# A change to a kernel

A Trainium2 kernel in Tile for eight cores. Each change is traced through the code before it is run; then its result is given, and at the end why.

## The reference

~~~python
import jax, jax.numpy as jnp
from jax import lax
import numpy as np
D_MODEL = 1024
BATCH = 1
SEQ = 512
DEPTH = 2
N_MIXERS = 2
N_A = (DEPTH + 1) // 2
N_B = DEPTH // 2
D_FF = 2816
LRU_WIDTH = D_MODEL
LRU_HEADS = 16
LRU_HEAD_DIM = LRU_WIDTH // LRU_HEADS
LRU_C = 8.0
CONV_WIDTH = 4
SG_WIDTH = D_MODEL
SG_HEADS = 8
SG_HEAD_DIM = SG_WIDTH // SG_HEADS
CHUNK = 128
NORM_EPS = 1e-6
kernel_name = "hybrid_rglru_chunked_gmlp_macaron"
def rms_norm(x, g):
    xf = x.astype(jnp.float32)
    y = xf * lax.rsqrt(jnp.mean(xf * xf, axis=-1, keepdims=True) + NORM_EPS)
    return (y * g.astype(jnp.float32)).astype(x.dtype)
def swiglu(x, w_in, w_out):
    g, u = jnp.split(x @ w_in, 2, axis=-1)
    return (jax.nn.silu(g) * u) @ w_out
def causal_depthwise_conv(x, w, b):
    k_width = w.shape[0]
    s = x.shape[1]
    xp = jnp.pad(x, ((0, 0), (k_width - 1, 0), (0, 0)))
    out = b + xp[:, 0:s] * w[0]
    for k in range(1, k_width):
        out = out + xp[:, k:k + s] * w[k]
    return out
def block_diag_linear(x, w, b):
    bsz, s, _ = x.shape
    h, dh, _ = w.shape
    xh = x.reshape(bsz, s, h, dh)
    return (jnp.einsum('bshi,hij->bshj', xh, w) + b).reshape(bsz, s, h * dh)
def rg_lru(x, w_a, b_a, w_x, b_x, lam):
    f32 = jnp.float32
    xf = x.astype(f32)
    gate_a = jax.nn.sigmoid(block_diag_linear(xf, w_a.astype(f32), b_a.astype(f32)))
    gate_x = jax.nn.sigmoid(block_diag_linear(xf, w_x.astype(f32), b_x.astype(f32)))
    log_a = -LRU_C * gate_a * jax.nn.softplus(-lam.astype(f32))
    a = jnp.exp(log_a)
    mult = jnp.sqrt(-jnp.expm1(2.0 * log_a))
    bx = xf * gate_x * mult
    def combine(left, right):
        a_l, b_l = left
        a_r, b_r = right
        return a_l * a_r, a_r * b_l + b_r
    _, h = lax.associative_scan(combine, (a, bx), axis=1)
    return h.astype(x.dtype)
def recurrent_mixer(x, w_in, conv_w, conv_b, gate_a_w, gate_a_b, gate_x_w, gate_x_b, lam, w_out):
    y, r = jnp.split(x @ w_in, 2, axis=-1)
    y = jax.nn.gelu(y)
    r = causal_depthwise_conv(r, conv_w, conv_b)
    h = rg_lru(r, gate_a_w, gate_a_b, gate_x_w, gate_x_b, lam)
    return (y * h) @ w_out
def spatial_gating_mixer(x, w_in, v_norm, w_s, b_s, w_out):
    bsz, s, _ = x.shape
    u, v = jnp.split(jax.nn.gelu(x @ w_in), 2, axis=-1)
    v = rms_norm(v, v_norm)
    h, p, _ = w_s.shape
    c = v.shape[-1] // h
    vc = v.reshape(bsz, s // p, p, h, c)
    causal = jnp.tril(jnp.ones((p, p), dtype=bool))
    ws = jnp.where(causal[None], w_s, jnp.zeros_like(w_s))
    sg = jnp.einsum('hpq,bnqhc->bnphc', ws, vc) + b_s.T[:, :, None]
    sg = sg.reshape(bsz, s, h * c)
    return (u * sg) @ w_out
def setup_float32(seed: int = 0) -> dict:
    key = jax.random.key(0)
    ks = jax.random.split(key, 32)
    f32 = jnp.float32
    def nrm(k, shape, fan_in):
        return jax.random.normal(k, shape, f32) * (fan_in ** -0.5)
    def gain(k, shape):
        return 1.0 + 0.05 * jax.random.normal(k, shape, f32)
    def small(k, shape):
        return 0.01 * jax.random.normal(k, shape, f32)
    x = jax.random.normal(ks[0], (BATCH, SEQ, D_MODEL), f32)
    a0 = jax.random.uniform(ks[14], (N_A, LRU_WIDTH), f32, 0.9, 0.999)
    p0 = a0 ** (1.0 / LRU_C)
    rec_lambda = jnp.log(p0) - jnp.log1p(-p0)
    return {
        "x": x,
        "ffn1_norm": gain(ks[1], (DEPTH, D_MODEL)),
        "ffn1_w_in": nrm(ks[2], (DEPTH, D_MODEL, 2 * D_FF), D_MODEL),
        "ffn1_w_out": nrm(ks[3], (DEPTH, D_FF, D_MODEL), D_FF),
        "mix_norm": gain(ks[4], (DEPTH, D_MODEL)),
        "ffn2_norm": gain(ks[5], (DEPTH, D_MODEL)),
        "ffn2_w_in": nrm(ks[6], (DEPTH, D_MODEL, 2 * D_FF), D_MODEL),
        "ffn2_w_out": nrm(ks[7], (DEPTH, D_FF, D_MODEL), D_FF),
        "rec_w_in": nrm(ks[8], (N_A, D_MODEL, 2 * LRU_WIDTH), D_MODEL),
        "rec_conv_w": nrm(ks[9], (N_A, CONV_WIDTH, LRU_WIDTH), CONV_WIDTH),
        "rec_conv_b": small(ks[10], (N_A, LRU_WIDTH)),
        "rec_gate_a_w": nrm(ks[11], (N_A, LRU_HEADS, LRU_HEAD_DIM, LRU_HEAD_DIM), LRU_HEAD_DIM),
        "rec_gate_a_b": small(ks[12], (N_A, LRU_HEADS, LRU_HEAD_DIM)),
        "rec_gate_x_w": nrm(ks[13], (N_A, LRU_HEADS, LRU_HEAD_DIM, LRU_HEAD_DIM), LRU_HEAD_DIM),
        "rec_gate_x_b": small(ks[15], (N_A, LRU_HEADS, LRU_HEAD_DIM)),
        "rec_lambda": rec_lambda,
        "rec_w_out": nrm(ks[16], (N_A, LRU_WIDTH, D_MODEL), LRU_WIDTH),
        "sg_w_in": nrm(ks[17], (N_B, D_MODEL, 2 * SG_WIDTH), D_MODEL),
        "sg_v_norm": gain(ks[18], (N_B, SG_WIDTH)),
        "sg_w_s": nrm(ks[19], (N_B, SG_HEADS, CHUNK, CHUNK), CHUNK),
        "sg_b_s": 1.0 + 0.1 * jax.random.normal(ks[20], (N_B, SG_HEADS, CHUNK), f32),
        "sg_w_out": nrm(ks[21], (N_B, SG_WIDTH, D_MODEL), SG_WIDTH),
        "final_norm": gain(ks[22], (D_MODEL,)),
    }
def reference_float32(x, ffn1_norm, ffn1_w_in, ffn1_w_out, mix_norm, ffn2_norm, ffn2_w_in, ffn2_w_out,
              rec_w_in, rec_conv_w, rec_conv_b, rec_gate_a_w, rec_gate_a_b, rec_gate_x_w, rec_gate_x_b,
              rec_lambda, rec_w_out, sg_w_in, sg_v_norm, sg_w_s, sg_b_s, sg_w_out, final_norm):
    h = x
    for i in range(DEPTH):
        h = h + 0.5 * swiglu(rms_norm(h, ffn1_norm[i]), ffn1_w_in[i], ffn1_w_out[i])
        hn = rms_norm(h, mix_norm[i])
        j = i // N_MIXERS
        if i % N_MIXERS == 0:
            m = recurrent_mixer(hn, rec_w_in[j], rec_conv_w[j], rec_conv_b[j], rec_gate_a_w[j], rec_gate_a_b[j],
                                rec_gate_x_w[j], rec_gate_x_b[j], rec_lambda[j], rec_w_out[j])
        else:
            m = spatial_gating_mixer(hn, sg_w_in[j], sg_v_norm[j], sg_w_s[j], sg_b_s[j], sg_w_out[j])
        h = h + m
        h = h + 0.5 * swiglu(rms_norm(h, ffn2_norm[i]), ffn2_w_in[i], ffn2_w_out[i])
    return rms_norm(h, final_norm)
_drawn_inputs = setup_float32
def setup_float32(seed=0):
    import zlib
    import numpy as np
    out = dict(_drawn_inputs(seed))
    spreads = {}
    factors = {'rec_gate_a_b': 48.25, 'rec_gate_x_b': 32.603, 'sg_v_norm': 3.62}
    for name, (base, spread) in spreads.items():
        noise = np.random.default_rng([zlib.crc32(name.encode()), seed]).standard_normal(out[name].shape)
        drawn = base * np.exp(spread * noise) if base else spread * noise
        out[name] = __import__('jax').numpy.asarray(drawn.astype(out[name].dtype))
    for name, factor in factors.items():
        out[name] = (out[name] * factor).astype(out[name].dtype)
    return out
def setup_inputs():
    return {k: jnp.asarray(v).astype(jnp.bfloat16) for k, v in setup_float32(0).items()}
def reference(**inputs):
    out = reference_float32(**{k: v.astype(jnp.float32) for k, v in inputs.items()})
    return jax.tree.map(lambda v: v.astype(jnp.bfloat16), out)
~~~

## The kernel

This version passes the check below. Parts that the changes do not touch are left out, as marked.

~~~python
import heapq
from concourse import mybir
import concourse.bass as bass
from concourse.masks import make_identity
BF = mybir.dt.bfloat16
F32 = mybir.dt.float32
I32 = mybir.dt.int32
ALU = mybir.AluOpType
ACTF = mybir.ActivationFunctionType
AX = mybir.AxisListType
NCH = 4
T = 128
D = 1024
KT = 8
FF = 352
EPS = 1e-6
NS = 6
MAGIC = 1597063007.0
NA, NB, NK = 0.9411765, 0.4705882, 1.00173
NQ = (NK * NB) ** 0.5
RA, RB, RC = -3.1477206393832047, 4.454175598622117, 0.4335691566076589
GROUP = [list(range(8))]
ALL = ("core_a", "core_b", "hbm")
def input_shard_spec():
    return {
        "ffn1_w_out": (None, ALL, None),
        "ffn2_w_out": (None, ALL, None),
        "rec_conv_w": (None, None, ALL),
        "rec_conv_b": (None, ALL),
        "rec_gate_a_w": (None, ALL, None, None),
        "rec_gate_a_b": (None, ALL, None),
        "rec_gate_x_w": (None, ALL, None, None),
        "rec_gate_x_b": (None, ALL, None),
        "rec_lambda": (None, ALL),
        "rec_w_out": (None, ALL, None),
        "sg_v_norm": (None, ALL),
        "sg_w_s": (None, ALL, None, None),
        "sg_b_s": (None, ALL, None),
        "sg_w_out": (None, ALL, None),
    }
class Buf:
    def __init__(self, pool, tag, shape, dt, bufs):
        self.pool, self.tag, self.shape, self.dt, self.bufs = pool, tag, shape, dt, bufs
        self.t = None
    def __getitem__(self, k):
        return self.t[k]
class Corners:
    def __init__(self, bank):
        self.bank, self.free = bank, [0, 1, 2]
    def tile(self, shape, dt, **_):
        i = self.free.pop(0)
        ap = self.bank[0:shape[0], i]
        return Corner((ap if dt == F32 else ap.bitcast(dt))[:, 0:shape[1]], i)
    def give(self, t):
        self.free.append(t.i)
class Corner:
    def __init__(self, ap, i):
        self.ap, self.i = ap, i
    def __getitem__(self, k):
        return self.ap[k]
class Op:
    __slots__ = ("eng", "dur", "fn", "deps", "lat", "c", "bonus", "bufs", "end", "n", "succ", "ready", "idx", "tail", "prio", "late")
class Plan:
    AFTER = {"PE": 0.2, "ACT": 0.145, "DVE": 0.13, "POOL": 0.1, "SP": 0.0}
    ENGINES = ("PE", "ACT", "DVE", "POOL", "SP")
    TICK = 3.413
    def __init__(self, fill):
        self.ops = []
        self.fill = fill
    def op(self, eng, dur, fn, deps=(), bufs=(), lat=0.0, c=0, bonus=0.0):
        o = Op()
        o.eng, o.dur, o.fn, o.lat = eng, dur, fn, lat
        o.deps = [d for d in deps if d is not None]
        o.bufs = list(bufs)
        o.c, o.bonus = c, bonus
        o.succ = []
        o.idx = len(self.ops)
        o.late = lat > 1 and dur < 0.2 and eng == "POOL"
        for d in o.deps:
            d.succ.append(o)
        self.ops.append(o)
        return o
    def _delay(self, a, b):
        if a.eng == "PE" == b.eng:
            return 0.0
        return self.AFTER[a.eng] + a.lat
    def play(self, step, noise, emit):
# ... lines 88 to 106 left out
        while done < len(ops):
# ... lines 108 to 116 left out
            for e in self.ENGINES:
# ... lines 118 to 150 left out
                for b in o.bufs:
                    if id(b) not in taken:
                        taken.add(id(b))
                        slots[b.tag] = slots.get(b.tag, 0) + 1
                        if emit:
                            b.t = b.pool.tile(b.shape, b.dt, name=b.tag, tag=b.tag, bufs=b.bufs)
# ... lines 157 to 177 left out
    def run(self):
        tries = [(step, noise) for step in (4.0, 5.0, 6.0) for noise in range(8)]
        best = min(tries, key=lambda t: self.play(*t, False))
        return self.play(*best, True)
def kernel(tc, ins, outs):
    nc = tc.nc
    out = outs[0]
    pid = nc.sync.partition_id()
    pid_act = nc.scalar.partition_id()
    with (
        tc.sbuf_pool(name="wt", bufs=1) as wp,
        tc.sbuf_pool(name="wk", bufs=1) as wk,
        tc.psum_pool(name="ps", bufs=1) as pp,
        tc.manual_schedule(),
    ):
        build(tc, nc, ins, out, pid, pid_act, wp, wk, pp)
def build(tc, nc, ins, out, pid, pid_act, wp, wk, pp):
    act_, dve, pe, pool, sp = nc.scalar, nc.vector, nc.tensor, nc.gpsimd, nc.sync
    x0 = wp.tile([128, D], BF, name="x0")
    hn0 = wp.tile([128, KT, T], BF, name="hn0")
    n1 = wp.tile([16, 128], BF, name="n1")
    prA = wp.tile([24, 128], BF, name="prA")
    prB = wp.tile([24, 128], BF, name="prB")
    xown = wp.tile([64, D], BF, name="xown")
    warm = wp.tile([128, 512], BF, name="warm")
    dummy = wp.tile([128, 1], F32, name="dummy")
    dve.memset(warm[:], 0.0)
    dve.memset(dummy[:], 0.0)
    for hh in range(2):
        sp.dma_start(out=x0[:, hh * 512:(hh + 1) * 512], in_=ins["x"][0, 0:T, hh * 512:(hh + 1) * 512])
    act_.activation(dummy[:], dummy[:], ACTF.Silu)
    act_.dma_start(out=n1[:], in_=ins["ffn1_norm"].rearrange("l (k p) -> (l k) p", p=128))
    xr = ins["x"][0].rearrange("(c s) d -> c s d", c=NCH)
    act_.dma_start(out=xown[:], in_=xr[:, bass.ds(pid_act * 16, 16), :])
    win, wout, mwin, mwout = {}, {}, {}, {}
    for key in ("f10", "f20", "f11", "f21"):
        win[key] = wp.tile([128, KT, 2, 384], BF, name=f"wi_{key}")
        wout[key] = wp.tile([128, 3, D], BF, name=f"wo_{key}")
    for key in ("rec", "sg"):
        mwin[key] = wp.tile([128, KT, 2, 128], BF, name=f"mwi_{key}")
        mwout[key] = wp.tile([128, D], BF, name=f"mwo_{key}")
    ident = wp.tile([128, 128], BF, name="ident")
    make_identity(nc, ident[:])
    for key in ("f10", "f20", "f11", "f21"):
        dve.memset(win[key][:, :, :, FF:384], 0.0)
    paced = []
    def load(out, in_, pace=True):
        d = sp.dma_start(out=out, in_=in_)
        if pace:
            if len(paced) >= 2:
                tc.add_manual_dep(d.ins, paced[-2].ins.name, mybir.DependencyInfo(
                    mybir.DependencyClass.Sync, mybir.DependencyReason.DATA), reason="pace")
            paced.append(d)
    def load_in(key, wi, l, gu, hh, pace=True):
        src = wi[l].rearrange("(k p) f -> p k f", p=128)
        load(win[key][:, hh * 4:(hh + 1) * 4, gu, 0:FF],
             src[:, hh * 4:(hh + 1) * 4, bass.ds(pid * FF + gu * 2816, FF)], pace)
    def load_out(key, wo, l, pace=True):
        load(wout[key][:, 0:2, :], wo[l, 0:256, :].rearrange("(k p) d -> p k d", p=128), pace)
        load(wout[key][0:96, 2, :], wo[l, 256:352, :], pace)
    def load_mix(key, wi, wo):
        src = wi[0].rearrange("(k p) f -> p k f", p=128)
        for gu in range(2):
            load(mwin[key][:, :, gu, :], src[:, :, bass.ds(pid * 128 + gu * 1024, 128)])
        load(mwout[key][:], wo[0])
    def load_ffn(key, wi, wo, l, pace=True):
        for gu in range(2):
            for hh in range(2):
                load_in(key, wi, l, gu, hh, pace)
        load_out(key, wo, l, pace)
    w1i, w1o, w2i, w2o = ins["ffn1_w_in"], ins["ffn1_w_out"], ins["ffn2_w_in"], ins["ffn2_w_out"]
    load_ffn("f10", w1i, w1o, 0, False)
    load_mix("rec", ins["rec_w_in"], ins["rec_w_out"])
    load(prB[0:16, :], ins["ffn2_norm"].rearrange("l (k p) -> (l k) p", p=128))
    load(prB[16:24, :], ins["final_norm"].rearrange("(k p) -> k p", p=128))
    load_ffn("f20", w2i, w2o, 0)
    load_ffn("f11", w1i, w1o, 1)
    load_mix("sg", ins["sg_w_in"], ins["sg_w_out"])
    wsraw = wp.tile([128, 128], BF, name="wsraw")
    bs = wp.tile([1, 128], BF, name="bs")
    gv = wp.tile([128, 128], BF, name="gv")
    load(wsraw[:], ins["sg_w_s"][0, 0])
    load(bs[:], ins["sg_b_s"][0])
    load(gv[:], ins["sg_v_norm"][0:1, :].broadcast_to([128, 128]))
    load_ffn("f21", w2i, w2o, 1)
    ones = wp.tile([128, 128], BF, name="ones")
    dve.memset(ones[:], 1.0 / D)
    epst = wp.tile([128, 16], BF, name="epst")
    dve.memset(epst[:], 0.0)
    hi = 1.02519989013671875e-3
    dve.memset(epst[0:1, :], hi)
    dve.memset(epst[32:33, :], EPS * D - hi)
    gw = wp.tile([128, 256], BF, name="gw")
    dve.memset(gw[:], 0.0)
    one1 = wp.tile([1, 128], BF, name="one1")
    dve.memset(one1[:], 1.0)
    rbuf = wp.tile([128, 3 + NCH * T], BF, name="rbuf")
    dve.memset(rbuf[:, 0:3], 0.0)
    hscan = [wp.tile([128, T], F32, name=f"hs{c}") for c in range(NCH)]
    hown = [wp.tile([128, KT, 16], F32, name=f"h{c}") for c in range(NCH)]
    n1t = wp.tile([128, 16], F32, name="n1t")
    pta = wp.tile([128, 24], F32, name="pta")
    ptb = wp.tile([128, 24], F32, name="ptb")
    sp2 = wp.tile([128, 1], F32, name="sp2")
    sp2b = wp.tile([128, 1], F32, name="sp2b")
    sqb = wp.tile([128, 1], F32, name="sqb")
    dve.memset(sqb[:], -0.5 * NQ)
    rsd = [[wp.tile([128, 8, 16], F32, name=f"rsd{i}_{c}") for c in range(NCH)] for i in range(2)]
    hb = wp.tile([128, 2], F32, name="hb")
    gvh = wp.tile([128, 128], F32, name="gvh")
    wsm = wp.tile([128, 128], BF, name="wsm")
    wsT = wp.tile([128, 128], BF, name="wsT")
    cdiag = wp.tile([128, 4, 128], BF, name="cdiag")
    adst = [[wp.tile([128, 8, 128], BF, name=f"ad{s}_{c}") for c in range(NCH)] for s in range(2)]
    gdst = [[wp.tile([128, 8, 128], BF, name=f"gd{s}_{c}") for c in range(NCH)] for s in range(2)]
    odst = [gdst[(NS - 1) % 2][c][:].rearrange("p r f -> p (r f)") for c in range(NCH)]
    sdst = [wp.tile([128, 9], F32, name=f"sd_{c}") for c in range(NCH)]
    for c in range(NCH):
        dve.memset(sdst[c][:, 8:9], EPS)
    def ad(s, c):
        return adst[s % 2][c]
    def gd(s, c):
        return gdst[s % 2][c]
    shared = [t[:] for ts in adst + gdst + rsd for t in ts] + [t[:, 0:8] for t in sdst]
    with tc.collective(replica_groups=GROUP, shared_outs=shared, sems=2 * NS * NCH + 4 * NCH) as cc:
        sems = list(cc.sems)
        NROW = {"ffn1_norm": (n1t, 0), "ffn2_norm": (ptb, 0), "final_norm": (ptb, 16)}
        rows = (
            ("lam", ins["rec_lambda"][:, :]),
            ("conv_w", ins["rec_conv_w"][0]),
            ("conv_b", ins["rec_conv_b"][:, :]),
            ("ba", ins["rec_gate_a_b"].rearrange("o h d -> o (h d)")),
            ("bx", ins["rec_gate_x_b"].rearrange("o h d -> o (h d)")),
            ("mix_norm", ins["mix_norm"].rearrange("l (k p) -> (l k) p", p=128)),
        )
        row = 0
        gwr = wp.tile([128, 2, 64], BF, name="gwr")
        prA_loads = []
        bank = pp.tile([128, 4, 128], F32, name="bank")
        junk_ps = bank[:, 3]
        corners = Corners(bank)
        def fill():
            for _ in range(4):
                pe.matmul(junk_ps, warm[:, 0:128], warm[:, 0:128], start=True, stop=True)
        P = Plan(fill)
        def B(tag, shape, dt=F32, bufs=2):
            return Buf(wk, tag, shape, dt, bufs)
        def PB(tag, shape, dt=F32, bufs=2):
            return Buf(pp, tag, shape, dt, bufs)
        def col(nm, i=0):
            t, r = NROW[nm]
            return t[:, r + i:r + i + 1]
        def cols8(nm, l=0):
            t, r = NROW[nm]
            return t[:, r + 8 * l:r + 8 * l + 8]
        def send(src_ap, dst_ap, **kw):
            sem = sems.pop()
            inc = cc.remote_dma_broadcast_einops(dst_ap, src_ap, remote_sem=sem, **kw)
            cc.wait_inc(sem, inc, acquire=[dst_ap])
        def rsqrt(v, dep, p, n, c, bonus, vbufs):
            cost = 0.065 + n / 960.0
            y = B("rsy0" + str(n), [p, n], I32, 3)
            o = P.op("DVE", cost, lambda: dve.tensor_scalar(y[:], v().bitcast(I32), -0.5, MAGIC, ALU.mult, ALU.add),
                     [dep], [y] + vbufs, c=c, bonus=bonus)
# ... lines 342 to 344 left out
            o = P.op("DVE", cost, lambda: dve.tensor_tensor(t[:], yap(), yap(), ALU.mult), [o], [t, y], **kw)
            o = P.op("DVE", cost, lambda: dve.tensor_tensor(z[:], t[:], v(), ALU.mult), [o], [t, z] + vbufs, **kw)
            o = P.op("DVE", cost, lambda: dve.scalar_tensor_tensor(w[:], z[:], RA, z[:], ALU.add, ALU.mult), [o], [z, w], **kw)
            o = P.op("DVE", cost, lambda: dve.scalar_tensor_tensor(r[:], w[:], RB, yap(), ALU.add, ALU.mult), [o], [w, r, y], **kw)
# ... lines 349 to 362 left out
        ops_n1 = P.op("DVE", 0.1, lambda: dve.tensor_scalar(n1t[:], np1[:], RC, None, ALU.mult), [o], [np1], bonus=900)
        def load_op(t):
            return P.op("SP", 0.0, lambda: None, [], lat=t, bonus=1000)
# ... lines 366 to 368 left out
        bn = 50
# ... lines 370 to 372 left out
        o = P.op("DVE", 0.07, lambda: dve.scalar_tensor_tensor(v[:], ss[:, 0:1], EPS, ss[:, 1:2], ALU.add, ALU.add), osq, [ss, v], bonus=bn)
        rs, o = rsqrt(lambda: v[:], o, 128, 1, 0, bn, [v])
        o = P.op("DVE", 0.2, lambda: dve.tensor_scalar(dg[:], ident[:], rs[:], None, ALU.mult), [o], [dg, rs], bonus=bn)
        hn_ready = []
        for half in range(2):
            xp = PB("y", [128, 4, 128], F32, 3)
            def mm(xp=xp, half=half):
                for k in range(4):
                    kk = half * 4 + k
                    pe.matmul(xp[:, k, :], x0[:, kk * 128:(kk + 1) * 128], dg[:], start=True, stop=True)
            om = P.op("PE", 0.3, mm, [o], [xp, dg], bonus=bn)
            if half == 0:
                oe = P.op("DVE", 0.6, lambda xp=xp: dve.tensor_tensor(
                    hn0[:, 0:4, :], xp[:], n1t[:, 0:4].unsqueeze(2).broadcast_to([128, 4, 128]), ALU.mult),
                    [om, ops_n1], [xp], bonus=bn)
            else:
                def ev(xp=xp):
                    for k in range(4):
                        act_.activation(hn0[:, 4 + k, :], xp[:, k, :], ACTF.Copy, scale=n1t[:, 4 + k:5 + k])
# ... lines 392 to 395 left out
        def xot():
            for k in range(KT):
                pe.transpose(xo[:, k, :], xown[:, k * 128:(k + 1) * 128], ident[0:64, 0:64])
        o = P.op("PE", 0.5, xot, [ld], [xo], bonus=30)
        res_ready = [
            P.op("DVE", 0.2, lambda c=c: dve.tensor_copy(hown[c][:], xo[:, :, c * 16:(c + 1) * 16]), [o], [xo], bonus=30, c=(c - 1) % 4)
            for c in range(NCH)
        ]
        def params(raw, dst, n, lo, ng, deps):
            def cp():
                dve.tensor_scalar(dst[:, lo:lo + ng], prp[:, lo:lo + ng], RC, None, ALU.mult)
                if lo:
                    dve.tensor_copy(dst[:, 0:lo], prp[:, 0:lo])
            prp = Buf(corners, "m", [128, 24], BF, 3)
            o = P.op("PE", 0.1, lambda: pe.transpose(prp[:, 0:n], raw[0:n, :], ident[0:n, 0:n]), deps, [prp], bonus=10)
            return P.op("DVE", 0.2, cp, [o], [prp], bonus=10)
        p_ready = params(prA, pta, row, 8, 16, prA_loads + [load_op(11.5)])
        pB_ready = params(prB, ptb, 24, 0, 24, [load_op(18.0)])
        def rec_params():
            act_.activation(sp2[:], col("lam"), ACTF.Softplus, scale=-1.0)
            act_.activation(dummy[:], dummy[:], ACTF.Silu)
        osp = P.op("ACT", 2.8, rec_params, [p_ready])
        def rec_params2():
            dve.tensor_scalar(sp2b[:], sp2[:], 2.000002, None, ALU.mult)
            dve.tensor_scalar(sp2[:], sp2[:], 2.0, None, ALU.mult)
            dve.tensor_scalar(hb[:, 0:1], col("ba"), 0.5, None, ALU.mult)
            dve.tensor_scalar(hb[:, 1:2], col("bx"), 0.5, None, ALU.mult)
            for i in range(2):
                for h in range(2):
                    dve.tensor_copy(gw[h * 64:(h + 1) * 64, i * 128 + h * 64:i * 128 + (h + 1) * 64],
                                    gwr[h * 64:(h + 1) * 64, i, :])
            for j in range(4):
                dve.tensor_scalar(cdiag[:, j, :], ident[:], col("conv_w", j), None, ALU.mult)
        rec_ready = P.op("DVE", 1.5, rec_params2, [osp, load_op(13.5)] + gw_loads)
        ld = load_op(50.0)
        o = P.op("POOL", 0.4, lambda: pool.affine_select(
            out=wsm[:], in_=wsraw[:], pattern=[[-1, 128]], compare_op=ALU.is_ge, fill=0.0, base=0, channel_multiplier=1), [ld])
        wsp = Buf(corners, "m", [128, 128], BF, 3)
        o = P.op("PE", 0.1, lambda: pe.transpose(wsp[:], wsm[:], ident[:]), [o], [wsp])
        def sgp():
            dve.tensor_copy(wsT[:], wsp[:])
            dve.tensor_scalar(gvh[:], gv[:], 0.5 * RC, None, ALU.mult)
        sg_ready = P.op("DVE", 0.4, sgp, [o], [wsp])
        def rhs(s, c, k):
            if s == 0 and c == 0:
                return hn0[:, k, :]
            return gd(s - 1, c)[:].rearrange("p r (k t) -> p k r t", k=KT)[:, k]
        def out_proj(s, c, dep, a, acts, w, nk, scale, odeps=[]):
            ysend = B("ysend", [128, 8, 128], BF, 3)
            evs = []
            for half in range(2):
                y = PB("y", [128, 4, 128], F32, 3)
                def mm(half=half, y=y):
                    for m in range(4):
                        mo = (half * 4 + m) * 128
                        for k in range(nk):
                            r = 96 if k == 2 else 128
                            lhsT = w[0:r, k, mo:mo + 128] if nk > 1 else w[:, mo:mo + 128]
                            pe.matmul(y[:, m, :], lhsT, acts(k)[0:r], start=(k == 0), stop=(k == nk - 1))
                o = P.op("PE", 4 * nk * 0.067, mm, [dep] + odeps, [y, a], c=c)
                def ev(half=half, y=y):
                    yv = ysend[:].rearrange("p s (m t) -> p m s t", m=KT)
                    act_.activation(yv[:, half * 4:(half + 1) * 4], y[:].rearrange("p m (s t) -> p m s t", s=8),
                                    ACTF.Copy, scale=scale)
                evs.append(P.op("ACT", 0.48, ev, [o], [y, ysend], c=c, bonus=2))
            return P.op("POOL", 0.1, lambda: send(ysend[:], ad(s, c)[:], rearrange="R p S f -> S p R f"),
                        evs, [ysend], lat=1.5, c=c, bonus=20)
        def in_proj(s, c, deps, w, gu, m, ps, sl):
            def mm():
                for k in range(KT):
                    pe.matmul(sl(ps), w[:, k, gu, m * 128:(m + 1) * 128], rhs(s, c, k), start=(k == 0), stop=(k == KT - 1))
            return P.op("PE", KT * 0.067, mm, deps, [ps], c=c)
        def ffn(s, c, key, scale, deps, udeps=[], odeps=[]):
            w = win[key]
            g = PB("g", [128, 3, 128])
            u = PB("u", [128, 3, 128])
            og = [in_proj(s, c, deps, w, 0, m, g, lambda ps, m=m: ps[:, m, :]) for m in range(3)]
            ou = [in_proj(s, c, deps + og + udeps, w, 1, m, u, lambda ps, m=m: ps[:, m, :]) for m in range(3)]
            sg = B("sgt", [128, 3, 128], F32, 2)
            a = B("act", [128, 3, 128], BF, 2)
            o = P.op("ACT", 0.4, lambda: act_.activation(sg[:], g[:], ACTF.Silu), og, [g, sg], c=c)
            o = P.op("DVE", 0.47, lambda: dve.tensor_tensor(a[:], sg[:], u[:], ALU.mult), [o] + ou, [sg, u, a], c=c, bonus=2)
            return out_proj(s, c, o, a, lambda k: a[:, k, :], wout[key], 3, scale, odeps)
        def scaled(ps, i, s, c, deps, nm, later):
            x = B(nm + "x", [128, T])
            rs = rsd[s // 3][c][:].rearrange("p r t -> p (r t)")
            if not later:
                return x, P.op("DVE", 0.2, lambda: dve.tensor_tensor(x[:], ps[:, i, :], rs, ALU.mult), deps, [ps, x], c=c)
            raw = B(nm + "raw", [128, T])
            o = P.op("ACT", 0.16, lambda: act_.activation(raw[:], ps[:, i, :], ACTF.Copy), deps[:1], [ps, raw], c=c)
            return x, P.op("POOL", 0.41, lambda: pool.tensor_tensor(x[:], raw[:], rs, ALU.mult), [o] + deps[1:], [raw, x], c=c)
        def gelu2(x, dep, nm, odt, c):
            x2, z2, th = (B(nm + q, [128, T]) for q in ("x2", "z2", "th"))
            g2 = B(nm + "g2", [128, T], odt)
            o = P.op("ACT", 0.2, lambda: act_.activation(x2[:], x[:], ACTF.Square), [dep], [x, x2], c=c)
            o = P.op("DVE", 0.2, lambda: dve.scalar_tensor_tensor(z2[:], x2[:], 1.0 / 0.044715, x[:], ALU.add, ALU.mult), [o], [x2, z2, x], c=c)
            o = P.op("ACT", 0.2, lambda: act_.activation(th[:], z2[:], ACTF.Tanh, scale=0.7978845608028654 * 0.044715), [o], [z2, th], c=c)
            o = P.op("DVE", 0.2, lambda: dve.scalar_tensor_tensor(g2[:], th[:], 1.0, x[:], ALU.add, ALU.mult), [o], [th, x, g2], c=c)
            return g2, o
        def gelu2_pool(x, dep, nm, c):
            x2, z, z2, th, th1, g2 = (B(nm + q, [128, T]) for q in ("x2", "z", "z2", "th", "th1", "g2"))
            o = P.op("ACT", 0.2, lambda: act_.activation(x2[:], x[:], ACTF.Square), [dep], [x, x2], c=c)
            o = P.op("ACT", 0.2, lambda: act_.activation(z[:], x2[:], ACTF.Copy, scale=0.044715, bias=1.0), [o], [x2, z], c=c)
            o = P.op("POOL", 0.41, lambda: pool.tensor_tensor(z2[:], z[:], x[:], ALU.mult), [o], [z, z2, x], c=c)
            o = P.op("ACT", 0.2, lambda: act_.activation(th[:], z2[:], ACTF.Tanh, scale=0.7978845608028654), [o], [z2, th], c=c)
            o = P.op("POOL", 0.27, lambda: pool.tensor_scalar(th1[:], th[:], 1.0, 1.0, ALU.mult, ALU.add), [o], [th, th1], c=c)
            o = P.op("POOL", 0.41, lambda: pool.tensor_tensor(g2[:], th1[:], x[:], ALU.mult), [o], [th1, x, g2], c=c)
            return g2, o
        scan_dep = [None]
        conv_dep = [None]
        def rec(s, c, deps, ors):
            w = mwin["rec"]
            ps = PB("g", [128, 2, 128])
            opr = in_proj(s, c, deps, w, 1, 0, ps, lambda p: p[:, 1, :])
            opy = in_proj(s, c, deps + [opr], w, 0, 0, ps, lambda p: p[:, 0, :])
            off = 3 + c * T
            rs = rsd[0][c][:].rearrange("p r t -> p (r t)")
            o = P.op("DVE", 0.2, lambda: dve.tensor_tensor(rbuf[:, off:off + T], ps[:, 1, :], rs, ALU.mult), [opr, ors], [ps], c=c, bonus=2)
# ... lines 514 to 516 left out
            def conv():
                for j in range(4):
                    b = off - 3 + j
                    pe.matmul(gp[:, 2, :], cdiag[:, j, :], rbuf[:, b:b + T], start=(j == 0), stop=(j == 3))
            o = P.op("PE", 0.27, conv, [o, prev, rec_ready], [gp], c=c, bonus=5)
            rcb = B("rcb", [128, T], BF)
            orc = P.op("ACT", 0.25, lambda: act_.activation(rcb[:], gp[:, 2, :], ACTF.Identity, bias=col("conv_b")), [o], [gp, rcb], c=c)
            def gates():
                for i in range(2):
                    pe.matmul(gp[:, i, :], gw[:, i * 128:(i + 1) * 128], rcb[:], start=True, stop=True)
            ogt = P.op("PE", 0.14, gates, [orc], [gp, rcb], c=c, bonus=5)
            ta, tx, tp, sq, ys, y1, e1, nr, av, tx1, m1, m2, w1, bx = (B(q, [128, T]) for q in (
                "ta", "tx", "tp", "nsq", "nys", "ny1", "ne1", "nr", "av", "tx1", "m1", "m2", "w1", "bx"))
            kw = dict(c=c, bonus=2)
            o = P.op("ACT", 0.25, lambda: act_.activation(ta[:], gp[:, 0, :], ACTF.Tanh, bias=hb[:, 0:1], scale=0.5), [ogt], [gp, ta], **kw)
            otp = P.op("ACT", 0.3, lambda: act_.activation(tp[:], ta[:], ACTF.Tanh, bias=sp2b[:], scale=sp2[:]), [o], [ta, tp], **kw)
            otx = P.op("ACT", 0.25, lambda: act_.activation(tx[:], gp[:, 1, :], ACTF.Tanh, bias=hb[:, 1:2], scale=0.5), [ogt], [gp, tx], c=c)
            o = P.op("POOL", 0.27, lambda: pool.tensor_scalar(tx1[:], tx[:], 1.0, 1.0, ALU.mult, ALU.add), [otx], [tx, tx1], c=c)
            om1 = P.op("POOL", 0.41, lambda: pool.tensor_tensor(m1[:], tx1[:], rcb[:], ALU.mult), [o], [tx1, m1, rcb], c=c)
            osq = P.op("ACT", 0.3, lambda: act_.activation(sq[:], tp[:], ACTF.Square, bias=sqb[:], scale=NQ), [otp], [tp, sq], **kw)
            oys = P.op("ACT", 0.2, lambda: act_.activation(ys[:], tp[:], ACTF.Copy, bias=NA, scale=-NB), [otp], [tp, ys], **kw)
            o = P.op("DVE", 0.2, lambda: dve.scalar_tensor_tensor(y1[:], sq[:], NK * (2.0 - NA - 0.25 * NB), ys[:], ALU.add, ALU.mult), [osq, oys], [sq, ys, y1], **kw)
            o = P.op("DVE", 0.2, lambda: dve.scalar_tensor_tensor(e1[:], tp[:], 1.0, y1[:], ALU.add, ALU.mult), [o], [tp, y1, e1], **kw)
            onr = P.op("DVE", 0.2, lambda: dve.scalar_tensor_tensor(nr[:], e1[:], -2.0, y1[:], ALU.add, ALU.mult), [o], [e1, y1, nr], **kw)
            oav = P.op("ACT", 0.2, lambda: act_.activation(av[:], nr[:], ACTF.Copy, bias=-1.0, scale=-2.0), [onr], [nr, av], **kw)
            om2 = P.op("POOL", 0.41, lambda: pool.tensor_tensor(m2[:], m1[:], tp[:], ALU.mult), [otp, om1], [tp, m1, m2], **kw)
            o1 = P.op("DVE", 0.2, lambda: dve.scalar_tensor_tensor(w1[:], m2[:], -RC, nr[:], ALU.mult, ALU.mult), [onr, om2], [nr, m2, w1], **kw)
            y, oy = rsqrt(lambda: tp[:], otp, 128, T, c, 2, [tp])
            o = P.op("DVE", 0.2, lambda: dve.tensor_tensor(bx[:], w1[:], y[:], ALU.mult), [oy, o1], [y, w1, bx], **kw)
            osc = P.op("DVE", 0.38, lambda: dve.tensor_tensor_scan(
                hscan[c][:], av[:], bx[:], 0.0 if c == 0 else hscan[c - 1][:, T - 1:T], ALU.mult, ALU.add),
                [o, oav, scan_dep[0]], [av, bx], c=c)
            scan_dep[0] = osc
            xy, oxy = scaled(ps, 0, s - 1, c, [opy, ors], "ry", True)
            g2, og = gelu2_pool(xy, oxy, "ry", c)
            a = B("ract", [128, T], BF)
            o = P.op("DVE", 0.2, lambda: dve.scalar_tensor_tensor(a[:], g2[:], 0.5, hscan[c][:], ALU.mult, ALU.mult), [osc, og], [g2, a], c=c)
            return out_proj(s, c, o, a, lambda k: a[:], mwout["rec"], 1, 1.0)
        def sgm(s, c, deps, ors):
            w = mwin["sg"]
            ps = PB("g", [128, 2, 128])
            opv = in_proj(s, c, deps, w, 1, 0, ps, lambda p: p[:, 1, :])
            opu = in_proj(s, c, deps + [opv], w, 0, 0, ps, lambda p: p[:, 0, :])
            xv, oxv = scaled(ps, 1, s - 1, c, [opv, ors], "sv", False)
            vt, ov = gelu2(xv, oxv, "sv", BF, c)
            v2 = PB("u", [128, 128], BF)
            ot = P.op("PE", 0.1, lambda: pe.transpose(v2[:], vt[:], ident[:]), [ov], [vt, v2], c=c, bonus=5)
            junk, st, ms = B("sjunk", [128, T]), B("st", [128, 1]), B("sms", [128, 1])
            o = P.op("ACT", 0.2, lambda: act_.activation(junk[:], v2[:], ACTF.Square, scale=0.5 / 32.0, accum_out=st[:]), [ot], [v2, junk, st], c=c)
            o = P.op("POOL", 0.1, lambda: send(st[:], sdst[c][:, 0:8], repeat="R p f -> S p (R f)"), [o], [st], lat=1.3, c=c, bonus=20)
            xu, oxu = scaled(ps, 0, s - 1, c, [opu, ors], "ry", True)
            u2, ou = gelu2_pool(xu, oxu, "ry", c)
            o = P.op("DVE", 0.1, lambda: dve.tensor_reduce(ms[:], sdst[c][:], AX.X, ALU.add), [o], [ms], c=c)
            rstd, o = rsqrt(lambda: ms[:], o, 128, 1, c, 2, [ms])
            vn = B("svn", [128, T], BF)
            o = P.op("DVE", 0.2, lambda: dve.scalar_tensor_tensor(vn[:], v2[:], rstd[:], gvh[:], ALU.mult, ALU.mult), [o, sg_ready], [v2, rstd, vn], c=c)
            sps = Buf(corners, "m", [128, 128], F32, 3)
            def spat():
                pe.matmul(sps[:], one1[:], bs[:], start=True, stop=False)
                pe.matmul(sps[:], vn[:], wsT[:], start=False, stop=True)
            o = P.op("PE", 0.35, spat, [o], [sps, vn], c=c, bonus=5)
            a = B("ract", [128, T], BF)
            o = P.op("DVE", 0.2, lambda: dve.scalar_tensor_tensor(a[:], u2[:], 0.5, sps[:], ALU.mult, ALU.mult), [o, ou], [u2, sps, a], c=c)
            return out_proj(s, c, o, a, lambda k: a[:], mwout["sg"], 1, 1.0)
        def owner(s, c, gname, gl, dep):
            bn = 8
            d = ad(s, c)
            t1, t2, t3 = B("t1", [128, 4, 128], BF), B("t2", [128, 2, 128], BF), B("t3", [128, 128])
            h = hown[c]
            o = P.op("DVE", 0.335, lambda: dve.tensor_tensor(t1[:], d[:, 0:4], d[:, 4:8], ALU.add), [dep], [t1], c=c, bonus=bn)
            o = P.op("DVE", 0.2, lambda: dve.tensor_tensor(t2[:], t1[:, 0:2], t1[:, 2:4], ALU.add), [o], [t1, t2], c=c, bonus=bn)
            o = P.op("DVE", 0.2, lambda: dve.tensor_tensor(t3[:], t2[:, 0], t2[:, 1], ALU.add), [o], [t2, t3], c=c, bonus=bn)
            hf = h[:].rearrange("p k t -> p (k t)")
            oh = P.op("DVE", 0.2, lambda: dve.tensor_tensor(hf, hf, t3[:], ALU.add), [o, res_ready[c]], [t3], c=c, bonus=bn)
            return norm(s, c, gname, gl, oh)
        def norm(s, c, gname, gl, oh):
            bn = 8
            h = hown[c]
            sq = B("hsq", [128, KT, 16], BF)
            osq = P.op("ACT", 0.2, lambda: act_.activation(sq[:], h[:], ACTF.Square), [oh], [sq], c=c, bonus=bn)
            last = s == NS - 1
            late = s in (0, NS - 2 - 1)
            gready = {"ffn1_norm": ops_n1, "mix_norm": p_ready}.get(gname, pB_ready)
            if late:
                hgb = B("hnsend", [128, KT, 16], BF, 3)
                o = P.op("DVE", 0.2, lambda: dve.tensor_tensor(
                    hgb[:], h[:], cols8(gname, gl).unsqueeze(2).broadcast_to([128, KT, 16]), ALU.mult), [oh, gready], [hgb], c=c, bonus=bn)
                sent = P.op("POOL", 0.1, lambda: send(hgb[:].rearrange("p k t -> p (k t)"), gd(s, c)[:], repeat="R p f -> S p R f"),
                            [o], [hgb], lat=1.5, c=c, bonus=20)
            else:
                hg = B("hgl" if last else "hg", [128, KT, 16], BF if last else F32)
                ohg = P.op("POOL", 0.41, lambda: pool.tensor_tensor(
                    hg[:], h[:], cols8(gname, gl).unsqueeze(2).broadcast_to([128, KT, 16]), ALU.mult), [oh, gready], [hg], c=c, bonus=bn)
            if last:
                return final(c, sq, osq, hg, ohg)
            nps = Buf(corners, "m", [128, 16], F32, 3)
            def nmm():
                pe.matmul(nps[:], ones[:], epst[:], start=True, stop=False)
                for k in range(KT):
                    pe.matmul(nps[:], ones[:], sq[:, k, :], start=False, stop=(k == KT - 1))
            o = P.op("PE", 0.22, nmm, [osq], [nps, sq], c=c, bonus=bn + 10)
            rstd, o = rsqrt(lambda: nps[:], o, 128, 16, c, bn, [nps])
            if late:
                o = P.op("POOL", 0.1, lambda: send(rstd[:], rsd[s // 3][c][:], repeat="R p f -> S p R f"),
                         [o], [rstd], lat=1.2, c=c, bonus=20)
                return sent, o
            hn = B("hnsend", [128, KT, 16], BF, 3)
            o = P.op("DVE", 0.2, lambda: dve.tensor_tensor(
                hn[:], hg[:], rstd[:].unsqueeze(1).broadcast_to([128, KT, 16]), ALU.mult), [o, ohg], [hn, hg, rstd], c=c, bonus=bn)
            return P.op("POOL", 0.1, lambda: send(hn[:].rearrange("p k t -> p (k t)"), gd(s, c)[:], repeat="R p f -> S p R f"),
                        [o], [hn], lat=1.5, c=c, bonus=20)
# ... lines 628 to 630 left out
            def nmm():
                pe.matmul(nps[:], epst[:], ones[:, 0:1], start=True, stop=False)
                for k in range(KT):
                    pe.matmul(nps[:], sq[:, k, :], ones[:, 0:1], start=False, stop=(k == KT - 1))
# ... lines 635 to 637 left out
            def tr():
                for k in range(KT):
                    pe.transpose(op[:, k * 128:(k + 1) * 128], hg[:, k, :], ident[:])
            ot = P.op("PE", 0.55, tr, [ohg], [op, hg], c=c, bonus=bn + 10)
            ob = B("ob", [16, D], BF)
            oa = P.op("DVE", 0.39, lambda: dve.tensor_scalar(ob[:, 0:512], op[:, 0:512], rstd[:], None, ALU.mult), [o, ot], [op, ob, rstd], c=c, bonus=bn)
# ... lines 644 to 664 left out
~~~

## The check

Each version is built for the chip and then run in the instruction-level simulator with its race detector on. The run must end, and the outputs must be finite and agree with the reference within bounds. A version can fail by a data race, a semaphore race, a deadlock, NaN or inf, wrong values, a read of memory that it has not written, or a refusal by the build. The simulator fills memory that was never written with NaN and refuses most reads of bytes that still belong to an earlier tile. Tile gives a tile its slot at its first write; tiles of one tag take their slots in the order in which the code first writes them, while other ready work may be reordered; a deadlock over slots is found when the kernel is built.

## Change 1, to the kernel above

~~~diff
--- before.py
+++ after.py
@@ -20,6 +20,7 @@
 NQ = (NK * NB) ** 0.5
 RA, RB, RC = -3.1477206393832047, 4.454175598622117, 0.4335691566076589
 GROUP = [list(range(8))]
+PE_SUM = []
 ALL = ("core_a", "core_b", "hbm")
 def input_shard_spec():
     return {
@@ -215,7 +216,7 @@
         wout[key] = wp.tile([128, 3, D], BF, name=f"wo_{key}")
     for key in ("rec", "sg"):
         mwin[key] = wp.tile([128, KT, 2, 128], BF, name=f"mwi_{key}")
-        mwout[key] = wp.tile([128, D], BF, name=f"mwo_{key}")
+        mwout[key] = wp.tile([128, 1, D], BF, name=f"mwo_{key}")
     ident = wp.tile([128, 128], BF, name="ident")
     make_identity(nc, ident[:])
     for key in ("f10", "f20", "f11", "f21"):
@@ -239,7 +240,7 @@
         src = wi[0].rearrange("(k p) f -> p k f", p=128)
         for gu in range(2):
             load(mwin[key][:, :, gu, :], src[:, :, bass.ds(pid * 128 + gu * 1024, 128)])
-        load(mwout[key][:], wo[0])
+        load(mwout[key][:, 0, :], wo[0])
     def load_ffn(key, wi, wo, l, pace=True):
         for gu in range(2):
             for hh in range(2):
@@ -288,7 +289,7 @@
     wsm = wp.tile([128, 128], BF, name="wsm")
     wsT = wp.tile([128, 128], BF, name="wsT")
     cdiag = wp.tile([128, 4, 128], BF, name="cdiag")
-    adst = [[wp.tile([128, 8, 128], BF, name=f"ad{s}_{c}") for c in range(NCH)] for s in range(2)]
+    adst = [[wp.tile([128, 2, 8, 64], BF, name=f"ad{s}_{c}") for c in range(NCH)] for s in range(2)]
     gdst = [[wp.tile([128, 8, 128], BF, name=f"gd{s}_{c}") for c in range(NCH)] for s in range(2)]
     odst = [gdst[(NS - 1) % 2][c][:].rearrange("p r f -> p (r f)") for c in range(NCH)]
     sdst = [wp.tile([128, 9], F32, name=f"sd_{c}") for c in range(NCH)]
@@ -299,7 +300,7 @@
     def gd(s, c):
         return gdst[s % 2][c]
     shared = [t[:] for ts in adst + gdst + rsd for t in ts] + [t[:, 0:8] for t in sdst]
-    with tc.collective(replica_groups=GROUP, shared_outs=shared, sems=2 * NS * NCH + 4 * NCH) as cc:
+    with tc.collective(replica_groups=GROUP, shared_outs=shared, sems=3 * NS * NCH + 4 * NCH) as cc:
         sems = list(cc.sems)
         NROW = {"ffn1_norm": (n1t, 0), "ffn2_norm": (ptb, 0), "final_norm": (ptb, 16)}
         rows = (
@@ -440,26 +441,36 @@
             if s == 0 and c == 0:
                 return hn0[:, k, :]
             return gd(s - 1, c)[:].rearrange("p r (k t) -> p k r t", k=KT)[:, k]
-        def out_proj(s, c, dep, a, acts, w, nk, scale, odeps=[]):
-            ysend = B("ysend", [128, 8, 128], BF, 3)
-            evs = []
+        def out_proj(s, c, parts, w, scale, odeps=[]):
+            sent = []
             for half in range(2):
                 y = PB("y", [128, 4, 128], F32, 3)
-                def mm(half=half, y=y):
-                    for m in range(4):
-                        mo = (half * 4 + m) * 128
-                        for k in range(nk):
-                            r = 96 if k == 2 else 128
-                            lhsT = w[0:r, k, mo:mo + 128] if nk > 1 else w[:, mo:mo + 128]
-                            pe.matmul(y[:, m, :], lhsT, acts(k)[0:r], start=(k == 0), stop=(k == nk - 1))
-                o = P.op("PE", 4 * nk * 0.067, mm, [dep] + odeps, [y, a], c=c)
-                def ev(half=half, y=y):
-                    yv = ysend[:].rearrange("p s (m t) -> p m s t", m=KT)
-                    act_.activation(yv[:, half * 4:(half + 1) * 4], y[:].rearrange("p m (s t) -> p m s t", s=8),
-                                    ACTF.Copy, scale=scale)
-                evs.append(P.op("ACT", 0.48, ev, [o], [y, ysend], c=c, bonus=2))
-            return P.op("POOL", 0.1, lambda: send(ysend[:], ad(s, c)[:], rearrange="R p S f -> S p R f"),
-                        evs, [ysend], lat=1.5, c=c, bonus=20)
+                ysend = B("ysend", [128, 8, 64], BF, 6)
+                split = half == 0 and len(parts) > 1
+                groups = [[pt for pt in parts if pt[4] is not parts[-1][4]], [pt for pt in parts if pt[4] is parts[-1][4]]] if split else [parts]
+                steps = [(g, range(4)) for g in groups] if split else [(parts, (0, 1)), (parts, (2, 3))]
+                evs = []
+                o = None
+                for gi, (g, ms) in enumerate(steps):
+                    def mm(g=g, ms=ms, gi=gi, y=y, half=half, split=split):
+                        for x in ([(m, i) for i in range(len(g)) for m in ms] if split else [(m, i) for m in ms for i in range(len(g))]):
+                            m, i = x
+                            a, ap, rows, k, _ = g[i]
+                            mo = (half * 4 + m) * 128
+                            start = (gi == 0 and x == (0, 0)) if split else i == 0
+                            stop = (gi == 1 and x == (3, len(g) - 1)) if split else i == len(g) - 1
+                            pe.matmul(y[:, m, :], w[0:rows, k, mo:mo + 128], ap(), start=start, stop=stop)
+                    o = P.op("PE", len(ms) * len(g) * 0.067, mm, [o] + [pt[4] for pt in g] + odeps, [y] + [pt[0] for pt in g], c=c)
+                    if split and gi == 0:
+                        continue
+                    lo, hi = (0, 4) if split else (ms[0], ms[-1] + 1)
+                    def ev(y=y, ysend=ysend, lo=lo, hi=hi):
+                        yv = ysend[:].rearrange("p s (m t) -> p m s t", m=4)
+                        act_.activation(yv[:, lo:hi], y[:, lo:hi].rearrange("p m (s t) -> p m s t", s=8), ACTF.Copy, scale=scale)
+                    evs.append(P.op("ACT", 0.051 + (hi - lo) * 0.107, ev, [o], [y, ysend], c=c, bonus=2))
+                sent.append(P.op("POOL", 0.1, lambda ysend=ysend, half=half: send(
+                    ysend[:], ad(s, c)[:, half], rearrange="R p S f -> S p R f"), evs, [ysend], lat=1.15 if half else 1.2, c=c, bonus=20))
+            return sent
         def in_proj(s, c, deps, w, gu, m, ps, sl):
             def mm():
                 for k in range(KT):
@@ -467,15 +478,25 @@
             return P.op("PE", KT * 0.067, mm, deps, [ps], c=c)
         def ffn(s, c, key, scale, deps, udeps=[], odeps=[]):
             w = win[key]
-            g = PB("g", [128, 3, 128])
-            u = PB("u", [128, 3, 128])
-            og = [in_proj(s, c, deps, w, 0, m, g, lambda ps, m=m: ps[:, m, :]) for m in range(3)]
-            ou = [in_proj(s, c, deps + og + udeps, w, 1, m, u, lambda ps, m=m: ps[:, m, :]) for m in range(3)]
-            sg = B("sgt", [128, 3, 128], F32, 2)
-            a = B("act", [128, 3, 128], BF, 2)
-            o = P.op("ACT", 0.4, lambda: act_.activation(sg[:], g[:], ACTF.Silu), og, [g, sg], c=c)
-            o = P.op("DVE", 0.47, lambda: dve.tensor_tensor(a[:], sg[:], u[:], ALU.mult), [o] + ou, [sg, u, a], c=c, bonus=2)
-            return out_proj(s, c, o, a, lambda k: a[:, k, :], wout[key], 3, scale, odeps)
+            g, u = PB("g", [128, 3, 128]), PB("u", [128, 3, 128])
+            sg, a = B("sgt", [128, 3, 128], F32, 3), B("act", [128, 3, 128], BF, 3)
+            o = None
+            parts = []
+            for ms in ((0, 1), (2,)):
+                lo, hi = ms[0], ms[-1] + 1
+                for m in ms:
+                    o = in_proj(s, c, deps + [o], w, 0, m, g, lambda ps, m=m: ps[:, m, :])
+                n = 0.0014 * 128 * len(ms)
+                og = P.op("ACT", 0.051 + (hi - lo) * 0.107, lambda lo=lo, hi=hi: act_.activation(sg[:, lo:hi], g[:, lo:hi], ACTF.Silu),
+                          [o], [g, sg], c=c)
+                for m in ms:
+                    o = in_proj(s, c, deps + [o] + udeps, w, 1, m, u, lambda ps, m=m: ps[:, m, :])
+                ou = P.op("DVE", 0.065 + (hi - lo) * 0.135, lambda lo=lo, hi=hi: dve.tensor_tensor(a[:, lo:hi], sg[:, lo:hi], u[:, lo:hi], ALU.mult),
+                          [og, o], [sg, u, a], c=c, bonus=2)
+                for m in ms:
+                    r = 96 if m == 2 else 128
+                    parts.append((a, lambda m=m, r=r: a[0:r, m, :], r, m, ou))
+            return out_proj(s, c, parts, wout[key], scale, odeps)
         def scaled(ps, i, s, c, deps, nm, later):
             x = B(nm + "x", [128, T])
             rs = rsd[s // 3][c][:].rearrange("p r t -> p (r t)")
@@ -551,7 +572,7 @@
             g2, og = gelu2_pool(xy, oxy, "ry", c)
             a = B("ract", [128, T], BF)
             o = P.op("DVE", 0.2, lambda: dve.scalar_tensor_tensor(a[:], g2[:], 0.5, hscan[c][:], ALU.mult, ALU.mult), [osc, og], [g2, a], c=c)
-            return out_proj(s, c, o, a, lambda k: a[:], mwout["rec"], 1, 1.0)
+            return out_proj(s, c, [(a, lambda: a[:], 128, 0, o)], mwout["rec"], 1.0)
         def sgm(s, c, deps, ors):
             w = mwin["sg"]
             ps = PB("g", [128, 2, 128])
@@ -577,17 +598,29 @@
             o = P.op("PE", 0.35, spat, [o], [sps, vn], c=c, bonus=5)
             a = B("ract", [128, T], BF)
             o = P.op("DVE", 0.2, lambda: dve.scalar_tensor_tensor(a[:], u2[:], 0.5, sps[:], ALU.mult, ALU.mult), [o, ou], [u2, sps, a], c=c)
-            return out_proj(s, c, o, a, lambda k: a[:], mwout["sg"], 1, 1.0)
+            return out_proj(s, c, [(a, lambda: a[:], 128, 0, o)], mwout["sg"], 1.0)
         def owner(s, c, gname, gl, dep):
             bn = 8
             d = ad(s, c)
-            t1, t2, t3 = B("t1", [128, 4, 128], BF), B("t2", [128, 2, 128], BF), B("t3", [128, 128])
             h = hown[c]
-            o = P.op("DVE", 0.335, lambda: dve.tensor_tensor(t1[:], d[:, 0:4], d[:, 4:8], ALU.add), [dep], [t1], c=c, bonus=bn)
-            o = P.op("DVE", 0.2, lambda: dve.tensor_tensor(t2[:], t1[:, 0:2], t1[:, 2:4], ALU.add), [o], [t1, t2], c=c, bonus=bn)
-            o = P.op("DVE", 0.2, lambda: dve.tensor_tensor(t3[:], t2[:, 0], t2[:, 1], ALU.add), [o], [t2, t3], c=c, bonus=bn)
             hf = h[:].rearrange("p k t -> p (k t)")
-            oh = P.op("DVE", 0.2, lambda: dve.tensor_tensor(hf, hf, t3[:], ALU.add), [o, res_ready[c]], [t3], c=c, bonus=bn)
+            if (s, c) in PE_SUM:
+                ps = Buf(corners, "m", [128, 128], F32, 3)
+                o = None
+                for half in range(2):
+                    def mm(half=half):
+                        for r in range(8):
+                            pe.matmul(ps[:, half * 64:half * 64 + 64], ident[:], d[:, half, r], start=(r == 0), stop=(r == 7))
+                    o = P.op("PE", 0.3, mm, [dep[half], o], [ps], c=c, bonus=bn + 10)
+                oh = P.op("DVE", 0.2, lambda: dve.tensor_tensor(hf, hf, ps[:], ALU.add), [o, res_ready[c]], [ps], c=c, bonus=bn)
+            else:
+                t1, t2, t3 = B("t1", [128, 4, 2, 64], BF), B("t2", [128, 2, 128], BF), B("t3", [128, 128])
+                o1 = [P.op("DVE", 0.2, lambda half=half: dve.tensor_tensor(t1[:, :, half], d[:, half, 0:4], d[:, half, 4:8], ALU.add),
+                           [dep[half]], [t1], c=c, bonus=bn) for half in range(2)]
+                t1f = lambda a, b: t1[:, a:b].rearrange("p r h f -> p r (h f)")
+                o = P.op("DVE", 0.2, lambda: dve.tensor_tensor(t2[:], t1f(0, 2), t1f(2, 4), ALU.add), o1, [t1, t2], c=c, bonus=bn)
+                o = P.op("DVE", 0.2, lambda: dve.tensor_tensor(t3[:], t2[:, 0], t2[:, 1], ALU.add), [o], [t2, t3], c=c, bonus=bn)
+                oh = P.op("DVE", 0.2, lambda: dve.tensor_tensor(hf, hf, t3[:], ALU.add), [o, res_ready[c]], [t3], c=c, bonus=bn)
             return norm(s, c, gname, gl, oh)
         def norm(s, c, gname, gl, oh):
             bn = 8
~~~

### Trace

1. Hunks in order.
 - `PE_SUM = []`: a new module constant.
 - `mwout`: [128, D] becomes [128, 1, D], with its load.
 - `adst`: [128, 8, 128] becomes [128, 2, 8, 64].
 - `sems`: 2*NS*NCH becomes 3*NS*NCH, plus the unchanged 4*NCH.
 - `out_proj`: takes `parts`, uses two `ysend` tiles [128, 8, 64] from 6 slots, two sends, split accumulation in tag "y", and returns a list.
 - `ffn`: order g0, g1, u0, u1, g2, u2; partial Silu and multiply; `sgt` and `act` go to 3 slots.
 - `rec` and `sgm`: new call form.
 - `owner`: reads halves; `t1` is [128, 4, 2, 64]; a branch on `PE_SUM`.

2. `mwout`. Does the matmul still read loaded bytes? The load writes `mwout[key][:, 0, :]`, 1024 columns. The mixer part is `(a, lambda: a[:], 128, 0, o)`, so the read is `w[0:128, 0, mo:mo + 128]` with mo = 0, 128, ..., 896. All of it is written by the load.

3. Semaphores. Before: 48 + 16 = 64. After: 72 + 16 = 88. Each of 6*4 = 24 `out_proj` calls pops one more than before, and the pool grows by exactly 24. Any margin stays as it was. 88 is below the 256 of a core. Each half pops its own semaphore, so no two increments serve one wait.

4. `out_proj` for a mixer. `len(parts)` is 1, so `split` is False in both halves. Steps are (parts, (0, 1)) and (parts, (2, 3)). For each m, i = 0: start = stop = True, one matmul per region. The start of m = 1 clears the bank's bits but not the data of m = 0, and nothing adds to m = 0 later. Correct.

5. `out_proj` for the ffn, half 1. Three parts, order m then i. m = 0: i = 0 start, i = 1, i = 2 stop; then m = 1 starts. Each group closes before the next start clears the bank. Correct.

6. `out_proj` for the ffn, half 0. `parts[-1][4]` is the second `ou`; parts 0 and 1 carry the first. Groups are [0, 1] and [2]. Step gi = 0 runs i outermost: (0,0) with start, (1,0), (2,0), (3,0), then (0,1) to (3,1). Question: does the (1,0) matmul, without start, add to stale data?
 - The tile y is 4*128*4 = 2048 bytes, one bank. The Trainium skill's PSUM page states that a start clears written-bits over the whole 2 KiB bank for the quadrants written, and that a later matmul without start overwrites where the bit is clear. Output has 128 partitions, so all four quadrants are cleared.
 - (1,0), (2,0), (3,0) therefore overwrite and set bits; (0,1) to (3,1) add. Step gi = 1 adds part 2 with rows = 96, k = 2, at m = 0..3. Sum is complete.
 - Stop is set only at gi = 1, x = (3, 0). The same page says that stop has no observable effect.

7. Can another start hit this bank between gi = 0 and gi = 1? The y tile owns its bank; fill writes `bank[:, 3]`, and the corners also lie in `bank`. Both steps list y in their bufs, so the plan counts y in use through gi = 1 and through `ev`. No start falls there.

8. PSUM engine overlap. In half 1, ACT may read `y[:, 0:2]` while PE writes `y[:, 2:4]` of one bank. Likewise Silu reads `g[:, 0:2]` before g2 is written, and DVE reads `u[:, 0:2]` before u2. Is anything ordering them? No explicit dependency does. The framework's bank tracker serializes any same-bank pair of two engines within a tensor, and here each pair is within one tile. Whichever is emitted first is waited on by the other, so no collision; the cost is time.

9. Layout of a half. `ysend` seen as "p s (m t) -> p m s t" with m = 4 gives t = 16. Source `y[:, lo:hi]` has s = 8, t = 16. Ranges 0:4, or 0:2 and 2:4, cover every byte before the send, which depends on all `evs`. The destination `ad(s, c)[:, half]` is [128, 8, 64], matching "S p R f" with f = 64.

10. `owner`. `PE_SUM` is empty, so the PE branch never runs. `t1[:, :, half]` is [128, 4, 64], as are `d[:, half, 0:4]` and `d[:, half, 4:8]`; each op depends on `dep[half]`, the send that waits for that half. `t1f(0, 2)` gives [128, 2, 128] in order (h f). Column half*64 + m*16 + t equals k*16 + t with k = half*4 + m, which is `hf`'s order. t2 depends on both `o1`. Values agree with the old sum.

11. Remote reuse of `ad`. At step s a peer writes ad[s % 2][c], last read by this core at s - 2. The peer's `out_proj(s, c)` needs gd(s - 1, c) from this core, sent after `oh` of step s - 1, which updates `hown[c]` after `oh` of step s - 2, which follows both half reads. For s = 2: the read at 0 comes before `oh` 0, then `oh` 1, then the send. Ordered for both halves. Peers' writes to `gd` at step s come after both halves of step s arrive, hence after this core's `in_proj` reads for step s.

12. `ffn` operands. `o` starts as None and `op` drops None. The first Silu depends on g1, which follows g0 in the chain; the multiply depends on `og` and u1. For m = 2 the part reads `a[0:96, 2, :]`, written by the second multiply, `lo` = 2, `hi` = 3. The lambdas bind lo, hi, m and r by default. `ap()` returns K = 96 rows against `w[0:96, 2, ...]`, which `load_out` fills.

13. Slots. `y` is taken at gi = 0 and held until part 2 arrives; that needs g, u, sg and a, already held, and no further y. `ysend` is freed by its send, which needs no t1. `t1` with 2 slots may wait for half 1, whose ops need no t1. No cycle appears. Bufs of gi = 0 are [y, a, a]; how `play` counts a repeated entry is in left-out lines and stays open. The caller of `owner` is also left out; it must only hand the list on.

14. Space. `ysend` is 6*1024 against 3*2048, equal; `sgt` adds 1536 bytes and `act` 768 bytes. Small growth, no sum needed. PSUM tags are unchanged.

15. Weighing. No fault is found. The riskiest access is the half-0 accumulation with a single start per bank, closed by `start = (gi == 0 and x == (0, 0))` together with the whole-bank clear; next come the partial reads of a bank under writing, closed by the bank tracker. What remains are the unseen `play` counts. The forecast is that the version passes.

Verdict before the run: it passes the check (chance of passing: 82 in 100).

### Result

The version passed the check.

## Why change 1 passed

A near version gave wrong values:

~~~text
AssertionError: relative error 3.815330e-01 > 2e-2
assert 0.38153295792915315 < 0.02
~~~

From that version to this one:

~~~diff
--- before.py
+++ after.py
@@ -453,5 +453,5 @@
                 o = None
                 for gi, (g, ms) in enumerate(steps):
-                    def mm(g=g, ms=ms, gi=gi, y=y, half=half):
+                    def mm(g=g, ms=ms, gi=gi, y=y, half=half, split=split):
                         for x in ([(m, i) for i in range(len(g)) for m in ms] if split else [(m, i) for m in ms for i in range(len(g))]):
                             m, i = x
~~~

The easiest break is the half-0 accumulation of the ffn, where `start` depends on `split`. The `mm` closures are made while `out_proj` builds the plan. They are called only when `return self.play(*best, True)` emits it, after the `for half in range(2)` loop has ended. Python looks up a free name at the call, so a `split` that is not bound as a default would hold the value from half 1, where `half == 0` fails: False. The default `split=split` keeps the value True for half 0.

The near version lacks only that default. `steps` and `if split and gi == 0` are evaluated during building, so half 0 still makes the groups of parts 0 and 1, then part 2. Its emitted `mm` then takes `i == 0` as `start`. At gi = 1 the group has one part, so all four matmuls carry start. By the Trainium skill's PSUM page, a matmul that starts a group overwrites, so parts 0 and 1 are lost in four of the eight output blocks, in each ffn. Values stay finite, and the message fits: relative error `3.815330e-01` against `2e-2`.

Mixers were untouched, since there `split` is False in both halves.

In the passing version `start` is true once, at `gi == 0 and x == (0, 0)`. The skill's rule of a whole-bank clear, then overwrite where the bit is clear, makes that single start sufficient.

The trace in hindsight. No step's conclusion proved false, but two reasons are worded wrongly. Step 10 calls `dep[half]` "the send that waits for that half": `cc.wait_inc` only declares the count and holds no engine, and it is the later reads of the acquired half of `ad` that wait for it. Step 3 says that no two increments serve one wait: each of the eight senders adds 2 to a half's semaphore, and what holds is that the two halves share none. Step 6 decided the case: its run of half 0 with one start, four overwrites for part 0, four additions for part 1 and four for part 2 is right. It took `split` as True without asking when `mm` reads it, and step 12 checked default bindings only for `lo`, `hi`, `m` and `r`. The default `split=split`, the line on which the near version fails, was therefore never closed. Step 15 named the right place but only the `start` expression.

Step 7 and the repeated-entry doubt in step 13 rested on the left-out lines of `play`; the caller in step 13 was also unprinted. The pass settles these for the simulated build, with no race, deadlock or stale read reported. The ordering argument of step 8 is likewise unrefuted in the simulator; on a chip it is not run.

To carry over. When matmul closures created in a loop are called after the loop ends, check that every loop-varying name deciding `start` or `stop` is bound as a default, not only the names used for slicing.
